# A change to a kernel

A Trainium2 kernel in raw Bass. Each change is traced through the code before it is run; then its result is given, and at the end why.

## The inputs

From the reference program:

~~~python
D_MODEL = 1024
BATCH = 1
SEQ = 256
DEPTH = 2
DEC_BATCH = 8
DEC_SEQ = 1
PAST_LEN = 2048
PAGE_SIZE = 128
N_MIXERS = 2
N_A = (DEPTH + 1) // 2
N_B = DEPTH // 2
GDN_HEADS = 8
GDN_DK = 128
GDN_DV = 128
CONV_W = 4
GDN_CHUNK = 64
GDN_CONV_DIM = GDN_HEADS * (2 * GDN_DK + GDN_DV)
GDN_PROJ = GDN_CONV_DIM + GDN_HEADS * GDN_DV + 2 * GDN_HEADS
ATT_HEADS = 8
KV_HEADS = 4
GROUP = ATT_HEADS // KV_HEADS
HEAD_DIM = D_MODEL // ATT_HEADS
ROT_DIM = HEAD_DIM // 4
ROPE_THETA = 500000.0
MOBA_BLOCK = 256
MOBA_TOPK = 3
Q_CHUNK = 16
ATT_PROJ = (ATT_HEADS + 2 * KV_HEADS) * HEAD_DIM
D_FF = 3584
N_EXPERTS = 8
TOP_K = 2
EPS = 1e-6
kernel_name = "hybrid_gdn_moba_decode_step"
~~~

The reference program's inputs, by name, type and shape:

~~~text
x_prompt: float32 [1, 256, 1024]
x_sample: float32 [8, 1, 1024]
state_conv: float32 [1, 8, 3, 3072]
state_delta: float32 [1, 8, 8, 128, 128]
cache_k: float32 [1, 160, 128, 4, 128]
cache_v: float32 [1, 160, 128, 4, 128]
page_table: int32 [8, 16]
norm_mix: float32 [2, 1024]
norm_ffn: float32 [2, 1024]
norm_final: float32 [1024]
gdn_w_in: float32 [1, 1024, 4112]
gdn_conv_w: float32 [1, 4, 3072]
gdn_a_log: float32 [1, 8]
gdn_dt_bias: float32 [1, 8]
gdn_o_norm: float32 [1, 128]
gdn_w_out: float32 [1, 1024, 1024]
att_w_in: float32 [1, 1024, 2048]
att_w_out: float32 [1, 1024, 1024]
ffn_w_gate: float32 [1, 1024, 3584]
ffn_w_up: float32 [1, 1024, 3584]
ffn_w_down: float32 [1, 3584, 1024]
moe_router: float32 [1, 1024, 8]
moe_w_gate: float32 [1, 8, 1024, 3584]
moe_w_up: float32 [1, 8, 1024, 3584]
moe_w_down: float32 [1, 8, 3584, 1024]
~~~

## The kernel

This version passes the check below. Parts that the changes do not touch are left out, as marked.

~~~python
from contextlib import ExitStack
import numpy as np
import concourse.bass as bass
from concourse import mybir
F32 = mybir.dt.float32
I32 = mybir.dt.int32
ALU = mybir.AluOpType
ACT = mybir.ActivationFunctionType
AX = mybir.AxisListType.X
P = 128
D = 1024
KT = D // P
NPR = 256
NS = 8
T = NPR + NS
TOK_TILES = ((0, P), (P, P), (NPR, NS))
H = 8
KVH = 4
DK = 128
CONV_W = 4
QKV = 3 * H
CH = 2
NI = CH * H
GRP = 4
NG = NI // GRP
LEVELS = 7
FT = 3584 // P
NE = 8
N_PAGES = 16
PAGE = 128
PPC = 8
BLOCKS = N_PAGES * PAGE // 256
TOPK = 3
ROT = 32
POS0 = N_PAGES * PAGE
SCALE = DK ** -0.5
EPS = 1e-6
BIG = 1e30
SLOTS = 8
SLOT = 4096
C_IN = 0
C_STATE = C_IN + 8
C_OUT = C_STATE + 2
C_GU = C_OUT + 2
C_DOWN = C_GU + FT // 2
C_AIN = C_DOWN + KT
C_K = C_AIN + 4
C_V = C_K + 2 * NS
C_AOUT = C_V + 2 * NS
C_MOE = C_AOUT + 2
MOE_CHUNKS = FT // 2 + KT
STORES = 6
assert C_MOE % SLOTS == 0
def fills_per_chunk(n):
    return 16 * (PPC if C_K <= n < C_AOUT else 1)
def full_value(n):
    return sum(fills_per_chunk(m) for m in range(n % SLOTS, n + 1, SLOTS))
def moe_fills(slot):
    return 16 * len(range(slot, MOE_CHUNKS, SLOTS))
CST = {}
_at = 0
for _name, _n in (("ident", P), ("ones", P), ("upper", P), ("causal", P), ("before", 64), ("eps", 2)):
    CST[_name] = (_at, _n)
    _at += _n
CST_N = _at
PRM = {}
_at = 0
for _name, _n in (("gain", 5 * KT), ("o_gain", 1), ("conv_w", QKV * CONV_W), ("a_log", H), ("dt_bias", H),
# ... lines 69 to 71 left out
PRM_N = _at
ROPE_N = ROT + 2 * T
def program(nc, x_in, cst_in, lmask_in, rope_in, prm_in, conv_in, table_in, gdn_in_w, state_in, gdn_out_w,
            ffn_gu, ffn_down, att_in_w, k_pages, v_pages, att_out_w, moe_gu, moe_down,
            y_out, convp_out, convs_out, deltap_out, deltas_out, kv_out):
    with ExitStack() as ctx:
        def sb(name, shape, dt=F32):
            return ctx.enter_context(nc.sbuf_tensor(name, shape, dt))
        def sem(name):
            return ctx.enter_context(nc.semaphore(name))
        ring = sb("ring", [P, SLOTS, SLOT])
        xT = sb("xT", [P, KT, T])
        hT = sb("hT", [P, KT, T])
        scr = sb("scr", [P, 48 * T])
        cst = sb("cst", [P, CST_N])
        prm = sb("prm", [P, PRM_N])
        conv_prev = sb("conv_prev", [P, QKV, CONV_W - 1, NS])
        raw = sb("raw", [P, 2, CONV_W - 1 + T])
        conv_last = sb("conv_last", [P, QKV, CONV_W - 1])
        conv_new = sb("conv_new", [P, QKV, NS])
        small = sb("small", [P, 768])
        table = sb("table", [1, NS * N_PAGES], I32)
        bank = [ctx.enter_context(nc.psum_tensor(f"bank{i}", [P, 512], F32))[:, :] for i in range(8)]
        def c_(name):
            a, n = CST[name]
            return cst[:, a:a + n]
        def p_(name):
            a, n = PRM[name]
            return prm[:, a:a + n]
        ident, ones, upper, causal = c_("ident"), c_("ones"), c_("upper"), c_("causal")
        before = c_("before").rearrange("p (i j) -> p i j", i=8)
        eps, eps_q = cst[:, CST["eps"][0]:CST["eps"][0] + 1], cst[:, CST["eps"][0] + 1:CST["eps"][0] + 2]
# ... lines 104 to 107 left out
        rms = raw[:, 0, CONV_W - 1:]
        def carve(base, at, *dims):
            n = int(np.prod(dims))
            v = base[:, at:at + n]
            if len(dims) == 2:
                v = v.rearrange("p (a b) -> p a b", b=dims[1])
            if len(dims) == 3:
                v = v.rearrange("p (a b c) -> p a b c", b=dims[1], c=dims[2])
            return v
# ... lines 117 to 121 left out
        core = ring[:, 4:8, :].rearrange("p s n -> p (s n)")
# ... lines 123 to 126 left out
        X = carve(core, 8192, NI, P)
        Z = carve(core, 10240, NI, P)
        Y = carve(core, 12288, NI, P)
# ... lines 130 to 138 left out
        sm_at = [0]
        def sm(*dims):
            v = carve(small, sm_at[0], *dims)
            sm_at[0] += int(np.prod(dims))
            return v
# ... lines 144 to 162 left out
        gate_b = carve(scr, FT * T, NE, T)
# ... lines 164 to 167 left out
        at = 16 * T + ROPE_N
# ... lines 169 to 193 left out
        den = carve(hflat, 1816, NS, H)
        bias_wide = scr[0:8, at - 1536:at - 512].rearrange("p (b n) -> p b n", b=8)
        r_at = FT * T + NE * T
        gate_d = carve(scr, r_at, NE, T)
        weighted = carve(scr, r_at + NE * T, 2, T)
        rl = sm(3, NE)
        rcmp = carve(scr, 0, 3 * NE, NE)
        req = carve(scr, 192, 3 * NE, NE)
        rrank = carve(scr, 384, 3, NE)
        rmax = carve(scr, 408, 3)
        rgate = carve(scr, 416, 3, NE)
        gT = scr[0:8, 448:448 + T]
        ring_full = [sem(f"ring_full{s}") for s in range(SLOTS)]
        x_loaded, prm_loaded, lmask_loaded, rope_loaded = sem("x_loaded"), sem("prm_loaded"), sem("lmask_loaded"), sem("rope_loaded")
        table_loaded = sem("table_loaded")
        stored = sem("stored")
        states_stored = sem("states_stored")
# ... lines 211 to 228 left out
            sem("sou"), sem("sout_ps"), sem("snew"))
        osq_done, osum, oroot, o_normed = sem("osq_done"), sem("osum"), sem("oroot"), sem("o_normed")
        outp, out_added = sem("outp"), sem("out_added")
        f_gate, f_up, f_silu, f_act, f_down, f_added = (sem(f"f_{n}") for n in ("gate", "up", "silu", "act", "down", "added"))
        m_gate, m_up, m_silu, m_act, m_down, m_added = (sem(f"m_{n}") for n in ("gate", "up", "silu", "act", "down", "added"))
        x_sum = sem("x_sum")
        aproj, aproj_sb, rot_ps, roped, v_ps, v_sb = sem("aproj"), sem("aproj_sb"), sem("rot_ps"), sem("roped"), sem("v_ps"), sem("v_sb")
        sc_ps, sc_max, sc_exp, p_sb, pT_ps, pT_sb, po_ps, po_sb = (
            sem("sc_ps"), sem("sc_max"), sem("sc_exp"), sem("p_sb"), sem("pT_ps"), sem("pT_sb"), sem("po_ps"), sem("po_sb"))
        k_read, l_sb, l_turned, st_red, st_turned, prod_done, lnew_ps, bias_done = (
            sem("k_read"), sem("l_sb"), sem("l_turned"), sem("st_red"), sem("st_turned"), sem("prod_done"), sem("lnew_ps"), sem("bias_done"))
        pn_arg, pn_exp, pnd_done, bias_ps, parg, pexp, den_ps, v_read, od_done = (
            sem("pn_arg"), sem("pn_exp"), sem("pnd_done"), sem("bias_ps"), sem("parg"), sem("pexp"), sem("den_ps"), sem("v_read"), sem("od_done"))
        aout, aout_added = sem("aout"), sem("aout_added")
        r_ps, r_arg, r_exp, r_gate, r_turned, r_diag, gb_ps, gb_sb = (
            sem("r_ps"), sem("r_arg"), sem("r_exp"), sem("r_gate"), sem("r_turned"), sem("r_diag"), sem("gb_ps"), sem("gb_sb"))
        mm = nc.tensor.matmul
        def tile4(n):
            return ring[:, n % SLOTS, :].rearrange("p (c k m) -> p c k m", c=4, k=KT)
        block = ctx.enter_context(nc.Block())
        @block.sync
        def _(sp):
# ... lines 251 to 272 left out
            def load(n, src, size=SLOT):
                slot_free(n)
                if 4 <= n - C_STATE < 8:
                    sp.wait_ge(core_done, 1)
                sp.dma_start(ring[:, n % SLOTS, 0:size], src).then_inc(ring_full[n % SLOTS], 16)
            for n in range(8):
                load(C_IN + n, gdn_in_w[n])
# ... lines 280 to 336 left out
        def _(pe):
            def arrived(n):
                pe.wait_ge(ring_full[n % SLOTS], full_value(n))
            def norm_sums(i):
                pe.wait_ge(squares, i + 1)
                for k in range(KT):
                    last = mm(bank[7][:, 0:T], ones, hT[:, k, :], start=(k == 0), stop=(k == KT - 1))
                last.then_inc(sum_sq, 1)
# ... lines 345 to 378 left out
            def turn(g, src):
                n = 2 * g + src
                if n >= 2:
                    pe.wait_ge(turned_sb, n - 1)
                for j in range(GRP):
                    i = GRP * g + j
                    c, h = i // H, i % H
                    last = nc.tensor.transpose(bank[6 + n % 2][:, P * j:P * (j + 1)],
                                               qkv[:, H * (1 + src) + h, P * c:P * (c + 1)], ident)
                last.then_inc(turned, 1)
# ... lines 389 to 517 left out
            def out_projection(first, src, src_ready, done, added):
                for d in range(KT):
                    if d % 4 == 0:
                        arrived(first + d // 4)
                    if d >= 4:
                        pe.wait_ge(added, d - 3)
                    for h in range(H):
                        if d == 0:
                            src_ready(h)
                        last = mm(bank[4 + d % 4][:, 0:T], tile4(first + d // 4)[:, d % 4, h, :], src[:, h, :],
                                  start=(h == 0), stop=(h == H - 1))
                    last.then_inc(done, 1)
            def o_ready(h):
                pe.wait_ge(o_normed, h + 1)
                if h == 0:
                    pe.wait_ge(o_sb, 4)
                    pe.wait_ge(s_sb, 4)
            out_projection(C_OUT, oT, o_ready, outp, out_added)
            def feed_forward(e, slot_of, wait_full, gate_s, up_s, act_s, down_s, added_s):
                for f in range(FT):
                    if f % 2 == 0:
                        wait_full(f // 2)
                    w = ring[:, slot_of(f // 2), :].rearrange("p (f u k m) -> p f u k m", f=2, u=2, k=KT)
                    pe.wait_ge(act_s, e * FT + f - 1) if not isinstance(e, int) or e * FT + f >= 2 else None
                    for u, s in ((0, gate_s), (1, up_s)):
                        for k in range(KT):
                            last = mm(bank[2 * (f % 2) + u][:, 0:T], w[:, f % 2, u, k, :], hT[:, k, :],
                                      start=(k == 0), stop=(k == KT - 1))
                        last.then_inc(s, 1)
                for d in range(KT):
                    wait_full(FT // 2 + d)
                    w = ring[:, slot_of(FT // 2 + d), 0:FT * P].rearrange("p (f m) -> p f m", m=P)
                    if not isinstance(e, int) or e * KT + d >= 3:
                        pe.wait_ge(added_s, e * KT + d - 2)
                    for f in range(FT):
                        if d == 0:
                            pe.wait_ge(act_s, e * FT + f + 1)
                        last = mm(bank[4 + d % 3][:, 0:T], w[:, f, :], aT[:, f, :], start=(f == 0), stop=(f == FT - 1))
                    last.then_inc(down_s, 1)
# ... lines 557 to 561 left out
            def rotate(c):
                pe.wait_ge(rope_loaded, 16)
                pe.wait_ge(aproj_sb, c + 1)
                if c >= 2:
                    pe.wait_ge(roped, c - 1)
                mm(bank[4 + c % 2][0:ROT, 0:T], rot_p, aq[:, c, :], start=True, stop=True).then_inc(rot_ps, 1)
# ... lines 568 to 586 left out
            def scores(h):
                if h >= 2:
                    pe.wait_ge(sc_max, h - 1)
                kv = 8 + h // 2
                mm(bank[h % 2][:, 0:P], aq[:, h, 0:P], aq[:, kv, 0:P], start=True, stop=True)
                mm(bank[h % 2][:, P:3 * P], aq[:, h, P:2 * P], aq[:, kv, 0:2 * P],
                   start=True, stop=True).then_inc(sc_ps, 1)
            def turn_probs(h):
                pe.wait_ge(p_sb, h + 1)
                if h >= 2:
                    pe.wait_ge(pT_sb, h - 1)
                for j in range(3):
                    last = nc.tensor.transpose(bank[2 + h % 2][:, P * j:P * (j + 1)], pr_s[:, h % 2, P * j:P * (j + 1)], ident)
                last.then_inc(pT_ps, 1)
            def values(h):
                pe.wait_ge(pT_sb, h + 1)
                pe.wait_ge(v_sb, 2)
                if h >= 2:
                    pe.wait_ge(po_sb, h - 1)
                b, kv = bank[4 + h % 2], h // 2
                mm(b[:, 0:P], v_tok[:, kv, :], pr_T[:, h % 2, 0:P], start=True, stop=True)
                mm(b[:, P:2 * P], v_tok[:, kv, :], pr_T[:, h % 2, P:2 * P], start=True, stop=False)
                mm(b[:, P:2 * P], v_tok[:, KVH + kv, :], pr_T[:, h % 2, 2 * P:3 * P],
                   start=False, stop=True).then_inc(po_ps, 1)
# ... lines 611 to 638 left out
            nc.tensor.transpose(bank[2][0:NS, 0:P], st_max, ident)
            nc.tensor.transpose(bank[2][0:NS, P:2 * P], st_sum, ident).then_inc(st_turned, 1)
            pe.wait_ge(bias_done, 1)
            pe.wait_ge(po_sb, H)
# ... lines 643 to 665 left out
            def att_ready(h):
                if h == 0:
                    pe.wait_ge(po_sb, H)
                    pe.wait_ge(od_done, 1)
# ... lines 670 to 673 left out
                for k in range(KT):
                    last = mm(bank[0][0:n, NE * i:NE * i + NE], hT[:, k, t0:t0 + n], router[:, k, :],
                              start=(k == 0), stop=(k == KT - 1))
            last.then_inc(r_ps, 1)
            pe.wait_ge(r_gate, 1)
            for i, (t0, n) in enumerate(TOK_TILES):
                last = nc.tensor.transpose(bank[1][0:NE, t0:t0 + n], rgate[0:n, i, :], ident[0:n, 0:n])
            last.then_inc(r_turned, 1)
            pe.wait_ge(r_diag, 1)
            for e in range(NE):
                if e >= 2:
                    pe.wait_ge(gb_sb, e - 1)
                mm(bank[2 + e % 2][:, 0:T], ones[0:NE, :], gate_d[0:NE, e, :], start=True, stop=True).then_inc(gb_ps, 1)
            pe.wait_ge(gb_sb, NE)
            def expert(e):
                def full(i):
                    s = i % SLOTS
                    pe.wait_ge(ring_full[s], e * moe_fills(s) + (full_value(C_MOE + s) + 16 * (i // SLOTS)))
                feed_forward(e, lambda i: i % SLOTS, full, m_gate, m_up, m_act, m_down, m_added)
            expert(0)
            with pe.Fori(1, NE) as e:
                expert(e)
            norm_sums(4)
        @block.scalar
        def _(act):
            steps = [0]
            def link(ins):
                steps[0] += 1
                ins.then_inc(act_link, 1)
                act.wait_ge(act_link, steps[0])
            A = nc.scalar.activation
            act.dma_start(xT[:, :, :], x_in).then_inc(x_loaded, 16)
            act.dma_start(cst[:, :], cst_in).then_inc(prm_loaded, 16)
            act.dma_start(prm[:, :], prm_in).then_inc(prm_loaded, 16)
# ... lines 708 to 710 left out
            def norm_root(i):
                act.wait_ge(sum_sq, i + 1)
                A(rms, bank[7][:, 0:T], ACT.Sqrt, bias=eps, scale=1.0 / D).then_inc(root, 1)
            act.wait_ge(consts_set, 1)
            norm_root(0)
            act.wait_ge(normed, KT)
            for c in range(QKV + 1):
                if c < QKV:
                    act.wait_ge(proj, c + 1)
                    if c >= 2:
                        act.wait_ge(conv_done, c - 1)
                        act.wait_ge(raw_saved, c - 1)
                    A(raw[:, c % 2, CONV_W - 1:], bank[c % 4][:, 0:T], ACT.Copy).then_inc(raw_ready, 1)
                if c >= 1:
                    act.wait_ge(conv_done, c)
                    A(qkv[:, c - 1, 0:NPR], qkv[:, c - 1, 0:NPR], ACT.Silu).then_inc(silu_done, 1)
            act.wait_ge(conv_s_done, 1)
            A(qkv[:, :, NPR:T], qkv[:, :, NPR:T], ACT.Silu).then_inc(silu_done, 1)
            for h in range(H):
                act.wait_ge(proj, QKV + h + 1)
                A(zT[:, h, :], bank[h % 4][:, 0:T], ACT.Silu).then_inc(z_ready, 1)
            for c in range(2 * H):
                act.wait_ge(qk_sum, c + 1)
                if c < H:
                    A(nrm[:, c, :], bank[c % 4][:, 0:T], ACT.Sqrt, bias=eps_q, scale=float(DK)).then_inc(qk_root, 1)
                else:
                    A(nrm[:, c, :], bank[c % 4][:, 0:T], ACT.Sqrt, bias=eps, scale=1.0).then_inc(qk_root, 1)
            act.wait_ge(gates_a, 1)
            A(beta, ba[:, :, 0:H], ACT.Exp, scale=-1.0)
            A(e_alog, p_("a_log"), ACT.Exp)
            link(A(t_exp, t_abs, ACT.Exp, scale=-1.0))
            A(t_exp, t_exp, ACT.Ln, bias=ones[:, 0:1]).then_inc(gates_e, 1)
            act.wait_ge(cum_sb, 1)
            A(neg_ecum, cum, ACT.Exp)
            A(e_end, e_end, ACT.Exp)
            A(ge_s[0:NS], gdec[0:NS, 2, :], ACT.Exp)
            A(to_end, to_end, ACT.Exp).then_inc(cum_exp, 1)
            def untuck(g):
                for src, dst in ((0, ktok), (1, vtok)):
                    n = 2 * g + src
                    act.wait_ge(turned, n + 1)
                    A(dst[:, GRP * g:GRP * (g + 1), :].rearrange("p i n -> p (i n)"), bank[6 + n % 2][:, :],
                      ACT.Copy).then_inc(turned_sb, 1)
            for g in range(NG):
                act.wait_ge(arg_done, g + 1)
                if g >= CH:
                    A(Y[:, GRP * (g - 2):GRP * (g - 1), :].rearrange("p i n -> p (i n)"), bank[0][:, :],
                      ACT.Exp).then_inc(ecum_row, 1)
                A(decT[:, g % 2, :], decT[:, g % 2, :], ACT.Exp).then_inc(dec_exp, 1)
                untuck(g)
            for c in range(CH):
                for g in range(2):
# ... lines 763 to 765 left out
                    A(oT[:, GRP * g:GRP * (g + 1), P * c:P * (c + 1)],
                      bank[6 + g][:, :].rearrange("p (h t) -> p h t", t=P), ACT.Copy).then_inc(o_sb, 1)
            for h in range(H):
                act.wait_ge(osum, h + 1)
                A(osq[:, h, :], bank[2 + h % 2][:, 0:T], ACT.Sqrt, bias=eps, scale=1.0 / DK).then_inc(oroot, 1)
            norm_root(1)
            def silus(e, gate_s, act_s, silu_s):
                for f in range(FT):
                    act.wait_ge(gate_s, e * FT + f + 1)
                    if not isinstance(e, int) or e * FT + f >= 2:
                        act.wait_ge(act_s, e * FT + f - 1)
                    A(sil[:, f % 2, :], bank[2 * (f % 2)][:, 0:T], ACT.Silu).then_inc(silu_s, 1)
            silus(0, f_gate, f_act, f_silu)
            norm_root(2)
            for c in range(16):
                act.wait_ge(aproj, c + 1)
                if c == 0:
                    act.dma_start(rope, rope_in).then_inc(rope_loaded, 16)
                A(aq[:, c, :], bank[c % 4][:, 0:T], ACT.Copy).then_inc(aproj_sb, 1)
            for t in range(CH):
                act.wait_ge(v_ps, t + 1)
                A(v_tok[:, KVH * t:KVH * (t + 1), :].rearrange("p i n -> p (i n)"), bank[6 + t][:, :],
                  ACT.Copy).then_inc(v_sb, 1)
            def p_exp(h):
                act.wait_ge(sc_max, h + 1)
                i, m = h % 2, 2 * (h % 2)
                A(pr_s[:, i, 0:P], pr_s[:, i, 0:P], ACT.Exp, bias=pmax[:, m:m + 1], accum_out=psums[:, m:m + 1])
                A(pr_s[:, i, P:3 * P], pr_s[:, i, P:3 * P], ACT.Exp, bias=pmax[:, m + 1:m + 2],
                  accum_out=psums[:, m + 1:m + 2]).then_inc(sc_exp, 1)
            def p_turned(h):
                act.wait_ge(pT_ps, h + 1)
                if h >= 2:
                    act.wait_ge(po_ps, h - 1)
                A(pr_T[:, h % 2, :], bank[2 + h % 2][:, 0:3 * P], ACT.Copy).then_inc(pT_sb, 1)
            def p_out(h):
                act.wait_ge(po_ps, h + 1)
                A(o_att[:, h, 0:NPR], bank[4 + h % 2][:, 0:NPR], ACT.Copy).then_inc(po_sb, 1)
            for i in range(H + 2):
                if i < H:
# ... lines 805 to 809 left out
            for i in range(2):
                act.wait_ge(k_read, NS * (i + 1))
                A(logit[:, 4 * i:4 * i + 4, :].rearrange("p b n -> p (b n)"), bank[6 + i][:, :], ACT.Copy).then_inc(l_sb, 1)
            act.wait_ge(pn_arg, 1)
            A(pn8, pn8, ACT.Exp).then_inc(pn_exp, 1)
            for i in range(2):
                act.wait_ge(parg, i + 1)
                A(prob[:, 4 * i:4 * i + 4, :], prob[:, 4 * i:4 * i + 4, :], ACT.Exp).then_inc(pexp, 1)
            norm_root(3)
            act.wait_ge(r_arg, 1)
            A(rgate, rgate, ACT.Exp).then_inc(r_exp, 1)
            for e in range(NE):
                act.wait_ge(gb_ps, e + 1)
                A(gate_b[:, e, :], bank[2 + e % 2][:, 0:T], ACT.Copy).then_inc(gb_sb, 1)
            silus(0, m_gate, m_act, m_silu)
            with act.Fori(1, NE) as e:
                silus(e, m_gate, m_act, m_silu)
            norm_root(4)
        @block.gpsimd
        def _(pool):
            steps = [0]
            def link(ins):
                steps[0] += 1
                ins.then_inc(pool_link, 1)
                pool.wait_ge(pool_link, steps[0])
            G = nc.gpsimd
            link(G.memset(raw[:, :, :], 0.0))
            link(G.memset(small[:, :], 0.0))
            G.memset(small[:, 766:767], 0.0).then_inc(consts_set, 1)
            for c in range(QKV):
                pool.wait_ge(raw_ready, c + 1)
                G.tensor_copy(conv_last[:, c, :], raw[:, c % 2, NPR:NPR + CONV_W - 1])
                G.tensor_copy(conv_new[:, c, :], raw[:, c % 2, NPR + CONV_W - 1:]).then_inc(raw_saved, 1)
            pool.wait_ge(raw_saved, QKV)
            pool.wait_ge(prm_loaded, 48)
            dst = qkv[:, :, NPR:T]
            tmp = nrm[:, 0, 0:QKV * NS].rearrange("p (c b) -> p c b", b=NS)
            wide_w = lambda j: conv_w[:, :, j:j + 1].to_broadcast([P, QKV, NS])
            link(G.tensor_tensor(dst, conv_prev[:, :, 0, :], wide_w(0), ALU.mult))
            for j in range(1, CONV_W):
                src = conv_prev[:, :, j, :] if j < CONV_W - 1 else conv_new[:, :, :]
                link(G.tensor_tensor(tmp, src, wide_w(j), ALU.mult))
                if j < CONV_W - 1:
                    link(G.tensor_tensor(dst, dst, tmp, ALU.add))
                else:
                    G.tensor_tensor(dst, dst, tmp, ALU.add).then_inc(conv_s_done, 1)
            pool.dma_start(convp_out, conv_last[:, :, :]).then_inc(stored, 16)
            pool.dma_start(convs_out[:, :, 0:CONV_W - 2, :], conv_prev[:, :, 1:, :]).then_inc(stored, 16)
            pool.dma_start(convs_out[:, :, CONV_W - 2, :], conv_new[:, :, :]).then_inc(stored, 16)
            pool.wait_ge(sread_ps, 1)
            pool.wait_ge(su_done, 1)
            for i in range(8):
                s = states[:, 8 * i:8 * i + 8, :]
                G.tensor_tensor(s, s, row_b[:, 1, 8 * i:8 * i + 8].unsqueeze(2).to_broadcast([P, 8, DK]),
                                ALU.mult).then_inc(sdecayed, 1)
            pool.wait_ge(st_sb, 1)
            for i in range(16):
                if i >= 2:
                    pool.wait_ge(sout_ps, i - 1)
                G.tensor_tensor(wide[:, i % 2, :].rearrange("p (a v) -> p a v", a=4),
                                kv_rows[:, 0, :].unsqueeze(1).to_broadcast([64, 4, DK]),
                                ident[0:64, 4 * i:4 * i + 4].unsqueeze(2).to_broadcast([64, 4, DK]),
                                ALU.mult).then_inc(st_sb, 1)
            pool.wait_ge(snew, 16)
            pool.dma_start(deltas_out, states[:, :, :]).then_inc(states_stored, 16)
            pool.wait_ge(s_sb, 4)
            pool.wait_ge(o_sb, 4)
            pool.dma_start(deltap_out, S_fin).then_inc(stored, 16)
            pool.wait_ge(stored, 64)
            pool.wait_ge(states_stored, 16)
            G.memset(small[:, 766:767], 0.0).then_inc(core_done, 1)
            pool.wait_ge(roped, 12)
            pool.wait_ge(aproj_sb, 16)
            pool.dma_start(kv_out, aq[:, 8:16, :]).then_inc(stored, 16)
            pool.wait_ge(normed, 5 * KT)
            pool.dma_start(y_out, hT[:, :, :]).then_inc(stored, 16)
        @block.vector
        def _(dve):
            steps = [0]
            def link(ins):
                steps[0] += 1
                ins.then_inc(dve_link, 1)
                dve.wait_ge(dve_link, steps[0])
            V = nc.vector
            def norm(i):
                V.tensor_tensor(hT[:, :, :], xT[:, :, :], xT[:, :, :], ALU.mult).then_inc(squares, 1)
                dve.wait_ge(root, i + 1)
                link(V.reciprocal(rms, rms))
                for k in range(KT):
                    V.scalar_tensor_tensor(out=hT[:, k, :], in0=xT[:, k, :], scalar=gain[:, i, k:k + 1], in1=rms,
                                           op0=ALU.mult, op1=ALU.mult).then_inc(normed, 1)
# ... lines 901 to 1064 left out
            def add_out(done, added):
                for d in range(KT):
                    dve.wait_ge(done, d + 1)
                    V.tensor_tensor(xT[:, d, :], xT[:, d, :], bank[4 + d % 4][:, 0:T], ALU.add).then_inc(added, 1)
                dve.wait_ge(added, KT)
            add_out(outp, out_added)
            norm(1)
            def gated(e, up_s, silu_s, act_s):
                for f in range(FT):
                    dve.wait_ge(silu_s, e * FT + f + 1)
                    dve.wait_ge(up_s, e * FT + f + 1)
                    V.tensor_tensor(aT[:, f, :], sil[:, f % 2, :], bank[2 * (f % 2) + 1][:, 0:T], ALU.mult)\
                        .then_inc(act_s, 1)
# ... lines 1078 to 1106 left out
            def p_scale(h):
                i, m = h % 2, 2 * (h % 2)
                dve.wait_ge(sc_exp, h + 1)
                link(V.reciprocal(prec[:, m:m + 2], psums[:, m:m + 2]))
                V.tensor_scalar(pr_s[:, i, 0:P], pr_s[:, i, 0:P], prec[:, m:m + 1], None, ALU.mult)
                V.tensor_scalar(pr_s[:, i, P:3 * P], pr_s[:, i, P:3 * P], prec[:, m + 1:m + 2], None, ALU.mult)\
                    .then_inc(p_sb, 1)
# ... lines 1114 to 1151 left out
            V.tensor_tensor(bias_wide, bias8.unsqueeze(1).to_broadcast([8, 8, P]),
                            ident[0:8, 0:8].unsqueeze(2).to_broadcast([8, 8, P]), ALU.mult).then_inc(bias_done, 1)
            V.scalar_tensor_tensor(out=pn8, in0=lnew, scalar=SCALE, in1=m8, op0=ALU.mult, op1=ALU.add).then_inc(pn_arg, 1)
            dve.wait_ge(pn_exp, 1)
            V.tensor_tensor(pnd[0:8], pn8.unsqueeze(2).to_broadcast([8, 8, 8]),
                            ident[0:8, 0:8].unsqueeze(1).to_broadcast([8, 8, 8]), ALU.mult).then_inc(pnd_done, 1)
            dve.wait_ge(bias_ps, 2)
            dve.wait_ge(l_sb, 2)
            for i in range(2):
                V.scalar_tensor_tensor(out=prob[:, 4 * i:4 * i + 4, :].rearrange("p b n -> p (b n)"),
                                       in0=logit[:, 4 * i:4 * i + 4, :].rearrange("p b n -> p (b n)"), scalar=SCALE,
                                       in1=bank[4 + i][:, :], op0=ALU.mult, op1=ALU.add).then_inc(parg, 1)
            link(V.tensor_copy(pnb.rearrange("p h b -> p (h b)"), bank[2][:, 256:320]))
            for i in range(2):
# ... lines 1166 to 1185 left out
            link(V.tensor_tensor(r4(req), other, own, ALU.is_equal))
            link(V.tensor_tensor(r4(req), r4(req), before.unsqueeze(1).to_broadcast([P, 3, NE, NE]), ALU.mult))
            link(V.tensor_tensor(rcmp, rcmp, req, ALU.add))
            link(V.tensor_reduce(rrank.rearrange("p t e -> p (t e)"), rcmp, AX, ALU.add))
            V.tensor_scalar(rrank, rrank, 1.5, None, ALU.is_lt)
            link(V.tensor_reduce(rmax, rl, AX, ALU.max))
            V.tensor_tensor(rgate, rl, rmax.unsqueeze(2).to_broadcast([P, 3, NE]), ALU.subtract).then_inc(r_arg, 1)
            dve.wait_ge(r_exp, 1)
            link(V.tensor_tensor(rgate, rgate, rrank, ALU.mult))
            link(V.tensor_reduce(rmax, rgate, AX, ALU.add))
            link(V.reciprocal(rmax, rmax))
            V.tensor_tensor(rgate, rgate, rmax.unsqueeze(2).to_broadcast([P, 3, NE]), ALU.mult).then_inc(r_gate, 1)
            dve.wait_ge(r_turned, 1)
            link(V.tensor_copy(gT, bank[1][0:NE, 0:T]))
            V.tensor_tensor(gate_d[0:NE], gT.unsqueeze(1).to_broadcast([NE, NE, T]),
                            ident[0:NE, 0:NE].unsqueeze(2).to_broadcast([NE, NE, T]), ALU.mult).then_inc(r_diag, 1)
            dve.wait_ge(gb_sb, NE)
            dve.wait_ge(stored, 16 * 5)
            def expert(e):
                gated(e, m_up, m_silu, m_act)
                for d in range(KT):
                    dve.wait_ge(m_down, e * KT + d + 1)
                    g = gate_b[:, e, :] if isinstance(e, int) else gate_b[:, bass.ds(e, 1), :].rearrange("p a t -> p (a t)")
                    V.tensor_tensor(weighted[:, d % 2, :], bank[4 + d % 3][:, 0:T], g, ALU.mult).then_inc(m_added, 1)
                    dve.wait_ge(m_added, e * KT + d + 1)
                    last = V.tensor_tensor(xT[:, d, :], xT[:, d, :], weighted[:, d % 2, :], ALU.add)
                last.then_inc(x_sum, 1)
                dve.wait_ge(x_sum, e + 1)
            expert(0)
            with dve.Fori(1, NE) as e:
                expert(e)
            norm(4)
def _constants():
    r = np.arange(P)
    c = {
        "ident": np.eye(P), "ones": np.ones((P, P)), "upper": r[:, None] <= r[None, :],
        "causal": np.where(r[None, :] <= r[:, None], 0.0, -BIG),
        "before": np.tile((np.arange(8)[None, :] < np.arange(8)[:, None]).reshape(1, 64), (P, 1)),
        "eps": np.tile(np.array([[EPS, EPS * DK]]), (P, 1)),
    }
    cst = np.concatenate([np.asarray(c[n], np.float32) for n in CST], axis=1)
    masks = []
    for level in range(LEVELS):
        s = 1 << level
        same = (r[:, None] // (2 * s)) == (r[None, :] // (2 * s))
        masks.append(same & ((r[:, None] // s) % 2 == 1) & ((r[None, :] // s) % 2 == 0))
    lmask = np.stack(masks, axis=1).reshape(P, LEVELS * P).astype(np.float32)
    half = ROT // 2
    rot = np.zeros((P, ROT), np.float32)
    rot[np.arange(half) + half, np.arange(half)] = -1.0
    rot[np.arange(half), np.arange(half) + half] = 1.0
    inv = np.power(np.float32(500000.0), -np.arange(half, dtype=np.float32) * np.float32(2.0 / ROT))
    pos = np.concatenate([np.arange(NPR), np.full(NS, POS0)]).astype(np.float32)
    ang = np.tile((pos[None, :] * inv[:, None]).astype(np.float32), (2, 1))
    rope = np.zeros((P, ROPE_N), np.float32)
    rope[:, :ROT] = rot
    rope[:ROT, ROT:ROT + T] = np.cos(ang)
    rope[:ROT, ROT + T:] = np.sin(ang)
    return cst, lmask, rope
def kernel(**inputs):
# ... lines 1246 to 1251 left out
    def columns(w, per_chunk):
        k, n = w.shape
        t = w.reshape(k // P, P, n // (P * per_chunk), per_chunk, P).transpose(2, 1, 3, 0, 4)
        return cont(t.reshape(t.shape[0], P, -1))
    def gate_up(g, u):
        e = g.shape[0]
        parts = [w.reshape(e, KT, P, FT // 2, 2, P).transpose(0, 3, 2, 4, 1, 5) for w in (g, u)]
        return cont(_np.stack(parts, axis=4)).reshape(e * (FT // 2), P, SLOT)
    def down(w):
        e = w.shape[0]
        return cont(w.reshape(e, FT, P, KT, P).transpose(0, 3, 2, 1, 4)).reshape(e * KT, P, FT * P)
# ... lines 1263 to 1267 left out
    prm = {
        "gain": gains.reshape(5, KT, P).transpose(2, 0, 1), "o_gain": a["gdn_o_norm"][0][:, None],
        "conv_w": a["gdn_conv_w"][0].reshape(CONV_W, QKV, P).transpose(2, 1, 0),
        "a_log": _np.tile(a["gdn_a_log"][0][None], (P, 1)), "dt_bias": _np.tile(a["gdn_dt_bias"][0][None], (P, 1)),
# ... lines 1272 to 1294 left out
    for name, v in given.items():
        arrays[f"in_{name}"] = cont(v)
        args.append(nc.dram_tensor(f"in_{name}", v.shape, _mybir.dt.from_np(v.dtype), kind="ExternalInput").ap())
    for name, shape in outs.items():
        args.append(nc.dram_tensor(f"out_{name}", shape, F32, kind="ExternalOutput").ap())
# ... lines 1300 to 1311 left out
~~~

## The check

Each version is built for the chip and then run in the instruction-level simulator with its race detector on. The run must end, and the outputs must be finite and agree with the reference within bounds. A version can fail by a data race, a semaphore race, a deadlock, NaN or inf, wrong values, a read of memory that it has not written, or a refusal by the build. The simulator fills memory that was never written with NaN and refuses most reads of bytes that still belong to an earlier tile.

## Change 1, to the kernel above

~~~diff
--- before.py
+++ after.py
@@ -49,6 +49,7 @@
 C_AOUT = C_V + 2 * NS
 C_MOE = C_AOUT + 2
 MOE_CHUNKS = FT // 2 + KT
+CAP = 96
 STORES = 6
 assert C_MOE % SLOTS == 0
 def fills_per_chunk(n):
@@ -59,7 +60,7 @@
     return 16 * len(range(slot, MOE_CHUNKS, SLOTS))
 CST = {}
 _at = 0
-for _name, _n in (("ident", P), ("ones", P), ("upper", P), ("causal", P), ("before", 64), ("eps", 2)):
+for _name, _n in (("ident", P), ("ones", P), ("upper", P), ("causal", P), ("before", 64), ("eps", 2), ("slot_no", CAP)):
     CST[_name] = (_at, _n)
     _at += _n
 CST_N = _at
@@ -91,6 +92,7 @@
         conv_new = sb("conv_new", [P, QKV, NS])
         small = sb("small", [P, 768])
         table = sb("table", [1, NS * N_PAGES], I32)
+        dense_flag = sb("dense_flag", [1, 1], I32)
         bank = [ctx.enter_context(nc.psum_tensor(f"bank{i}", [P, 512], F32))[:, :] for i in range(8)]
         def c_(name):
             a, n = CST[name]
@@ -197,11 +199,26 @@
         gate_d = carve(scr, r_at, NE, T)
         weighted = carve(scr, r_at + NE * T, 2, T)
         rl = sm(3, NE)
+        sm_at[0] = 0
+        rpos = sm(3, NE + 1)
+        rgate = sm(3, NE + 1)
+        rrank = sm(3, NE)
+        counts = sm(NE)
+        over = sm(1)
+        s_act = carve(scr, 0, FT, CAP)
+        at = FT * CAP
+        htok = carve(scr, at, 3, D); at += 3 * D
+        xe = carve(scr, at, KT, CAP); at += KT * CAP
+        pick = carve(scr, at, 3, CAP); at += 3 * CAP
+        pick_g = carve(scr, at, 3, CAP); at += 3 * CAP
+        spread = scr[0:CAP, at:at + T]; at += T
+        yeT = carve(scr, at, KT, CAP); at += KT * CAP
+        ye = scr[0:CAP, at:at + D]; at += D
+        s_sil = carve(scr, at, 2, CAP); at += 2 * CAP
+        assert at <= 48 * T
         rcmp = carve(scr, 0, 3 * NE, NE)
         req = carve(scr, 192, 3 * NE, NE)
-        rrank = carve(scr, 384, 3, NE)
         rmax = carve(scr, 408, 3)
-        rgate = carve(scr, 416, 3, NE)
         gT = scr[0:8, 448:448 + T]
         ring_full = [sem(f"ring_full{s}") for s in range(SLOTS)]
         x_loaded, prm_loaded, lmask_loaded, rope_loaded = sem("x_loaded"), sem("prm_loaded"), sem("lmask_loaded"), sem("rope_loaded")
@@ -232,6 +249,10 @@
         f_gate, f_up, f_silu, f_act, f_down, f_added = (sem(f"f_{n}") for n in ("gate", "up", "silu", "act", "down", "added"))
         m_gate, m_up, m_silu, m_act, m_down, m_added = (sem(f"m_{n}") for n in ("gate", "up", "silu", "act", "down", "added"))
         x_sum = sem("x_sum")
+        pos_ps, over_set, h_turned, h_tok = sem("pos_ps"), sem("over_set"), sem("h_turned"), sem("h_tok")
+        picked, gathered, xe_sb, yT_sb, y_turned, ye_sb, spread_ps, spread_sb, comb, comb_added = (
+            sem("picked"), sem("gathered"), sem("xe_sb"), sem("yT_sb"), sem("y_turned"), sem("ye_sb"), sem("spread_ps"),
+            sem("spread_sb"), sem("comb"), sem("comb_added"))
         aproj, aproj_sb, rot_ps, roped, v_ps, v_sb = sem("aproj"), sem("aproj_sb"), sem("rot_ps"), sem("roped"), sem("v_ps"), sem("v_sb")
         sc_ps, sc_max, sc_exp, p_sb, pT_ps, pT_sb, po_ps, po_sb = (
             sem("sc_ps"), sem("sc_max"), sem("sc_exp"), sem("p_sb"), sem("pT_ps"), sem("pT_sb"), sem("po_ps"), sem("po_sb"))
@@ -677,22 +698,114 @@
             last.then_inc(r_ps, 1)
             pe.wait_ge(r_gate, 1)
             for i, (t0, n) in enumerate(TOK_TILES):
-                last = nc.tensor.transpose(bank[1][0:NE, t0:t0 + n], rgate[0:n, i, :], ident[0:n, 0:n])
-            last.then_inc(r_turned, 1)
-            pe.wait_ge(r_diag, 1)
-            for e in range(NE):
-                if e >= 2:
-                    pe.wait_ge(gb_sb, e - 1)
-                mm(bank[2 + e % 2][:, 0:T], ones[0:NE, :], gate_d[0:NE, e, :], start=True, stop=True).then_inc(gb_ps, 1)
-            pe.wait_ge(gb_sb, NE)
-            def expert(e):
+                out = bank[0][0:n, 32 + NE * i:32 + NE * (i + 1)]
+                for j in range(i):
+                    mm(out, ones[:, 0:n], rrank[:, j, :], start=(j == 0), stop=False)
+                mm(out, upper[0:n, 0:n], rrank[0:n, i, :], start=(i == 0), stop=True)
+            for i, (t0, n) in enumerate(TOK_TILES):
+                last = mm(bank[0][0:1, 64:64 + NE], ones[0:n, 0:1], rrank[0:n, i, :], start=(i == 0), stop=(i == 2))
+            last.then_inc(pos_ps, 1)
+            for i, (t0, n) in enumerate(TOK_TILES):
+                for half in range(2):
+                    m = 2 * i + half
+                    if m >= 2:
+                        pe.wait_ge(h_tok, m - 1)
+                    for j in range(4):
+                        last = nc.tensor.transpose(bank[2 + half][0:n, P * j:P * (j + 1)],
+                                                   hT[:, 4 * half + j, t0:t0 + n], ident)
+                    last.then_inc(h_turned, 1)
+            pe.wait_ge(h_tok, 6)
+            def expert_full(e):
                 def full(i):
-                    s = i % SLOTS
-                    pe.wait_ge(ring_full[s], e * moe_fills(s) + (full_value(C_MOE + s) + 16 * (i // SLOTS)))
-                feed_forward(e, lambda i: i % SLOTS, full, m_gate, m_up, m_act, m_down, m_added)
-            expert(0)
-            with pe.Fori(1, NE) as e:
-                expert(e)
+                    sl = i % SLOTS
+                    pe.wait_ge(ring_full[sl], e * moe_fills(sl) + (full_value(C_MOE + sl) + 16 * (i // SLOTS)))
+                return full
+            def gather(e):
+                pe.wait_ge(picked, e + 1)
+                for half in range(2):
+                    for j in range(4):
+                        k = 4 * half + j
+                        for i, (t0, n) in enumerate(TOK_TILES):
+                            last = mm(bank[6 + half][:, CAP * j:CAP * (j + 1)], htok[0:n, i, P * k:P * (k + 1)],
+                                      pick[0:n, i, :], start=(i == 0), stop=(i == 2))
+                    last.then_inc(gathered, 1)
+            def turn_y(e):
+                pe.wait_ge(yT_sb, e * KT + KT)
+                pe.wait_ge(xe_sb, 2 * e + 4)
+                for half in range(2):
+                    for j in range(4):
+                        last = nc.tensor.transpose(bank[6 + half][0:CAP, P * j:P * (j + 1)], yeT[:, 4 * half + j, :], ident)
+                    last.then_inc(y_turned, 1)
+            def combine(e, d):
+                if d == 0:
+                    pe.wait_ge(ye_sb, 2 * e + 2)
+                if d >= 2:
+                    pe.wait_ge(comb_added, e * KT + d - 1)
+                mm(bank[6 + d % 2][:, 0:T], ye[:, P * d:P * (d + 1)], spread, start=True, stop=True).then_inc(comb, 1)
+            def sparse_expert(e, first):
+                full = expert_full(e)
+                for f in range(FT):
+                    if not first:
+                        if f == 4:
+                            turn_y(e - 1)
+                        if 8 <= f < 8 + KT:
+                            combine(e - 1, f - 8)
+                    if f == 18:
+                        if not first:
+                            pe.wait_ge(comb_added, e * KT)
+                        for i, (t0, n) in enumerate(TOK_TILES):
+                            last = nc.tensor.transpose(bank[6][0:CAP, t0:t0 + n], pick_g[0:n, i, :], ident[0:n, 0:n])
+                        last.then_inc(spread_ps, 1)
+                    if f % 2 == 0:
+                        full(f // 2)
+                    if f == 0:
+                        pe.wait_ge(xe_sb, 2 * e + 2)
+                    w = ring[:, (f // 2) % SLOTS, :].rearrange("p (f u k m) -> p f u k m", f=2, u=2, k=KT)
+                    if not first or f >= 2:
+                        pe.wait_ge(m_act, e * FT + f - 1)
+                    for u, sm_ in ((0, m_gate), (1, m_up)):
+                        for k in range(KT):
+                            last = mm(bank[2 * (f % 2) + u][:, 0:CAP], w[:, f % 2, u, k, :], xe[:, k, :],
+                                      start=(k == 0), stop=(k == KT - 1))
+                        last.then_inc(sm_, 1)
+                for d in range(KT):
+                    if d == 2:
+                        pe.wait_ge(spread_sb, e + 1)
+                        gather(e + 1)
+                    full(FT // 2 + d)
+                    w = ring[:, (FT // 2 + d) % SLOTS, 0:FT * P].rearrange("p (f m) -> p f m", m=P)
+                    if not first or d >= 2:
+                        pe.wait_ge(yT_sb, e * KT + d - 1)
+                    for f in range(FT):
+                        if d == 0:
+                            pe.wait_ge(m_act, e * FT + f + 1)
+                        last = mm(bank[4 + d % 2][:, 0:CAP], w[:, f, :], s_act[:, f, :], start=(f == 0), stop=(f == FT - 1))
+                    last.then_inc(m_down, 1)
+            def dense_expert(e):
+                feed_forward(e, lambda i: i % SLOTS, expert_full(e), m_gate, m_up, m_act, m_down, m_added)
+            pe.wait_ge(over_set, 1)
+            dense = pe.value_load(dense_flag[0:1, 0:1], min_val=0, max_val=1)
+            with pe.If(dense == 0):
+                gather(0)
+                sparse_expert(0, True)
+                with pe.Fori(1, NE) as e:
+                    sparse_expert(e, False)
+                turn_y(NE - 1)
+                for d in range(KT):
+                    combine(NE - 1, d)
+            with pe.Else():
+                for i, (t0, n) in enumerate(TOK_TILES):
+                    last = nc.tensor.transpose(bank[1][0:NE, t0:t0 + n], rgate[0:n, i, 0:NE], ident[0:n, 0:n])
+                last.then_inc(r_turned, 1)
+                pe.wait_ge(r_diag, 2)
+                for e in range(NE):
+                    if e >= 2:
+                        pe.wait_ge(gb_sb, e - 1)
+                    mm(bank[2 + e % 2][:, 0:T], ones[0:NE, :], gate_d[0:NE, e, :], start=True, stop=True).then_inc(gb_ps, 1)
+                pe.wait_ge(gb_sb, NE)
+                dense_expert(0)
+                with pe.Fori(1, NE) as e:
+                    dense_expert(e)
             norm_sums(4)
         @block.scalar
         def _(act):
@@ -817,13 +930,63 @@
                 A(prob[:, 4 * i:4 * i + 4, :], prob[:, 4 * i:4 * i + 4, :], ACT.Exp).then_inc(pexp, 1)
             norm_root(3)
             act.wait_ge(r_arg, 1)
-            A(rgate, rgate, ACT.Exp).then_inc(r_exp, 1)
-            for e in range(NE):
-                act.wait_ge(gb_ps, e + 1)
-                A(gate_b[:, e, :], bank[2 + e % 2][:, 0:T], ACT.Copy).then_inc(gb_sb, 1)
-            silus(0, m_gate, m_act, m_silu)
-            with act.Fori(1, NE) as e:
-                silus(e, m_gate, m_act, m_silu)
+            A(rgate[:, :, 0:NE], rgate[:, :, 0:NE], ACT.Exp).then_inc(r_exp, 1)
+            for i, (t0, n) in enumerate(TOK_TILES):
+                for half in range(2):
+                    m = 2 * i + half
+                    act.wait_ge(h_turned, m + 1)
+                    A(htok[0:n, i, 512 * half:512 * (half + 1)], bank[2 + half][0:n, :], ACT.Copy).then_inc(h_tok, 1)
+            def take_gathered(e):
+                for half in range(2):
+                    act.wait_ge(gathered, 2 * e + half + 1)
+                    A(xe[:, 4 * half:4 * half + 4, :].rearrange("p k n -> p (k n)"), bank[6 + half][:, 0:4 * CAP],
+                      ACT.Copy).then_inc(xe_sb, 1)
+            def take_turned(e):
+                for half in range(2):
+                    act.wait_ge(y_turned, 2 * e + half + 1)
+                    if not isinstance(e, int) or e > 0:
+                        act.wait_ge(comb, e * KT)
+                    A(ye[:, 512 * half:512 * (half + 1)], bank[6 + half][0:CAP, :], ACT.Copy).then_inc(ye_sb, 1)
+            def sparse_expert(e, first):
+                for f in range(FT):
+                    if f == 4 and not first:
+                        if isinstance(e, int):
+                            take_turned(e - 1)
+                        else:
+                            for half in range(2):
+                                act.wait_ge(y_turned, 2 * e + half - 1)
+                                A(ye[:, 512 * half:512 * (half + 1)], bank[6 + half][0:CAP, :], ACT.Copy).then_inc(ye_sb, 1)
+                    if f == 18:
+                        act.wait_ge(spread_ps, e + 1)
+                        if not first:
+                            act.wait_ge(comb, e * KT)
+                        A(spread, bank[6][0:CAP, 0:T], ACT.Copy).then_inc(spread_sb, 1)
+                    act.wait_ge(m_gate, e * FT + f + 1)
+                    if not first or f >= 2:
+                        act.wait_ge(m_act, e * FT + f - 1)
+                    A(s_sil[:, f % 2, :], bank[2 * (f % 2)][:, 0:CAP], ACT.Silu).then_inc(m_silu, 1)
+                for d in range(KT):
+                    if d == 2:
+                        take_gathered(e + 1)
+                    act.wait_ge(m_down, e * KT + d + 1)
+                    if not first and d == 0:
+                        act.wait_ge(y_turned, 2 * e)
+                    A(yeT[:, d, :], bank[4 + d % 2][:, 0:CAP], ACT.Copy).then_inc(yT_sb, 1)
+            act.wait_ge(over_set, 1)
+            dense = act.value_load(dense_flag[0:1, 0:1], min_val=0, max_val=1)
+            with act.If(dense == 0):
+                take_gathered(0)
+                sparse_expert(0, True)
+                with act.Fori(1, NE) as e:
+                    sparse_expert(e, False)
+                take_turned(NE - 1)
+            with act.Else():
+                for e in range(NE):
+                    act.wait_ge(gb_ps, e + 1)
+                    A(gate_b[:, e, :], bank[2 + e % 2][:, 0:T], ACT.Copy).then_inc(gb_sb, 1)
+                silus(0, m_gate, m_act, m_silu)
+                with act.Fori(1, NE) as e:
+                    silus(e, m_gate, m_act, m_silu)
             norm_root(4)
         @block.gpsimd
         def _(pool):
@@ -1189,19 +1352,51 @@
             link(V.tensor_reduce(rrank.rearrange("p t e -> p (t e)"), rcmp, AX, ALU.add))
             V.tensor_scalar(rrank, rrank, 1.5, None, ALU.is_lt)
             link(V.tensor_reduce(rmax, rl, AX, ALU.max))
-            V.tensor_tensor(rgate, rl, rmax.unsqueeze(2).to_broadcast([P, 3, NE]), ALU.subtract).then_inc(r_arg, 1)
+            V.tensor_tensor(rgate[:, :, 0:NE], rl, rmax.unsqueeze(2).to_broadcast([P, 3, NE]), ALU.subtract).then_inc(r_arg, 1)
             dve.wait_ge(r_exp, 1)
-            link(V.tensor_tensor(rgate, rgate, rrank, ALU.mult))
-            link(V.tensor_reduce(rmax, rgate, AX, ALU.add))
+            rg = rgate[:, :, 0:NE]
+            link(V.tensor_tensor(rg, rg, rrank, ALU.mult))
+            link(V.tensor_reduce(rmax, rg, AX, ALU.add))
             link(V.reciprocal(rmax, rmax))
-            V.tensor_tensor(rgate, rgate, rmax.unsqueeze(2).to_broadcast([P, 3, NE]), ALU.mult).then_inc(r_gate, 1)
-            dve.wait_ge(r_turned, 1)
-            link(V.tensor_copy(gT, bank[1][0:NE, 0:T]))
-            V.tensor_tensor(gate_d[0:NE], gT.unsqueeze(1).to_broadcast([NE, NE, T]),
-                            ident[0:NE, 0:NE].unsqueeze(2).to_broadcast([NE, NE, T]), ALU.mult).then_inc(r_diag, 1)
-            dve.wait_ge(gb_sb, NE)
+            V.tensor_tensor(rg, rg, rmax.unsqueeze(2).to_broadcast([P, 3, NE]), ALU.mult).then_inc(r_gate, 1)
+            dve.wait_ge(pos_ps, 1)
+            link(V.memset(rpos, -1.0))
+            V.tensor_tensor(rpos[:, 0:2, 0:NE], bank[0][:, 32:32 + 2 * NE].rearrange("p (i e) -> p i e", i=2), rrank[:, 0:2, :],
+                            ALU.mult)
+            V.tensor_tensor(rpos[0:NS, 2, 0:NE], bank[0][0:NS, 32 + 2 * NE:32 + 3 * NE], rrank[0:NS, 2, :], ALU.mult)
+            link(V.tensor_copy(counts[0:1, :], bank[0][0:1, 64:64 + NE]))
+            V.tensor_scalar(rpos[:, :, 0:NE], rpos[:, :, 0:NE], -1.0, None, ALU.add)
+            link(V.tensor_reduce(over[0:1, :], counts[0:1, :], AX, ALU.max))
+            V.tensor_scalar(dense_flag[:, :], over[0:1, :], CAP + 0.5, None, ALU.is_gt).then_inc(over_set, 1)
+            dve.wait_ge(over_set, 1)
             dve.wait_ge(stored, 16 * 5)
-            def expert(e):
+            def pick_tokens(e):
+                for i, (t0, n) in enumerate(TOK_TILES):
+                    at_e = e if isinstance(e, slice) else bass.ds(e, 1)
+                    V.tensor_scalar(pick_g[0:n, i, :], c_("slot_no")[0:n], rpos[0:n, i, at_e], rgate[0:n, i, at_e],
+                                    ALU.is_equal, ALU.mult)
+                    last = V.tensor_scalar(pick[0:n, i, :], c_("slot_no")[0:n], rpos[0:n, i, at_e], None, ALU.is_equal)
+                last.then_inc(picked, 1)
+            def add_combined(e, d):
+                dve.wait_ge(comb, e * KT + d + 1)
+                V.tensor_tensor(xT[:, d, :], xT[:, d, :], bank[6 + d % 2][:, 0:T], ALU.add).then_inc(comb_added, 1)
+            def sparse_expert(e, first):
+                for f in range(FT):
+                    if not first and 8 <= f < 8 + KT:
+                        dve.wait_ge(comb, e * KT + (f - 8 + 1 - KT))
+                        if f == 8:
+                            dve.wait_ge(comb_added, (e - 1) * KT)
+                        V.tensor_tensor(xT[:, f - 8, :], xT[:, f - 8, :], bank[6 + f % 2][:, 0:T], ALU.add)\
+                            .then_inc(comb_added, 1)
+                    if f == 22:
+                        dve.wait_ge(spread_ps, e + 1)
+                        dve.wait_ge(gathered, 2 * e + 2)
+                        pick_tokens(e + 1)
+                    dve.wait_ge(m_silu, e * FT + f + 1)
+                    dve.wait_ge(m_up, e * FT + f + 1)
+                    V.tensor_tensor(s_act[:, f, :], s_sil[:, f % 2, :], bank[2 * (f % 2) + 1][:, 0:CAP], ALU.mult)\
+                        .then_inc(m_act, 1)
+            def dense_expert(e):
                 gated(e, m_up, m_silu, m_act)
                 for d in range(KT):
                     dve.wait_ge(m_down, e * KT + d + 1)
@@ -1211,9 +1406,25 @@
                     last = V.tensor_tensor(xT[:, d, :], xT[:, d, :], weighted[:, d % 2, :], ALU.add)
                 last.then_inc(x_sum, 1)
                 dve.wait_ge(x_sum, e + 1)
-            expert(0)
-            with dve.Fori(1, NE) as e:
-                expert(e)
+            dense = dve.value_load(dense_flag[0:1, 0:1], min_val=0, max_val=1)
+            with dve.If(dense == 0):
+                pick_tokens(0)
+                sparse_expert(0, True)
+                with dve.Fori(1, NE) as e:
+                    sparse_expert(e, False)
+                for d in range(KT):
+                    add_combined(NE - 1, d)
+                dve.wait_ge(comb_added, NE * KT)
+            with dve.Else():
+                dve.wait_ge(r_turned, 1)
+                V.tensor_copy(gT, bank[1][0:NE, 0:T]).then_inc(r_diag, 1)
+                dve.wait_ge(r_diag, 1)
+                V.tensor_tensor(gate_d[0:NE], gT.unsqueeze(1).to_broadcast([NE, NE, T]),
+                                ident[0:NE, 0:NE].unsqueeze(2).to_broadcast([NE, NE, T]), ALU.mult).then_inc(r_diag, 1)
+                dve.wait_ge(gb_sb, NE)
+                dense_expert(0)
+                with dve.Fori(1, NE) as e:
+                    dense_expert(e)
             norm(4)
 def _constants():
     r = np.arange(P)
@@ -1221,7 +1432,7 @@
         "ident": np.eye(P), "ones": np.ones((P, P)), "upper": r[:, None] <= r[None, :],
         "causal": np.where(r[None, :] <= r[:, None], 0.0, -BIG),
         "before": np.tile((np.arange(8)[None, :] < np.arange(8)[:, None]).reshape(1, 64), (P, 1)),
-        "eps": np.tile(np.array([[EPS, EPS * DK]]), (P, 1)),
+        "eps": np.tile(np.array([[EPS, EPS * DK]]), (P, 1)), "slot_no": np.tile(np.arange(CAP)[None], (P, 1)),
     }
     cst = np.concatenate([np.asarray(c[n], np.float32) for n in CST], axis=1)
     masks = []
~~~

### Trace

1. Hunks in order.
   - `CAP = 96` is added, and `slot_no` adds 96 columns to `cst`. `dense_flag` is [1,1] int32.
   - `small` is carved again from 0: `rpos` 27, `rgate` 27, `rrank` 24, `counts` 8, `over` 1.
   - `scr` gets `s_act`, `htok`, `xe`, `pick`, `pick_g`, `spread`, `yeT`, `ye`, `s_sil`. `rrank` and `rgate` leave `scr`.
   - Fourteen semaphores are added.
   - PE: positions and counts go into bank 0, `hT` is turned through banks 2 and 3, then a branch holds the sparse or the dense experts.
   - ACT: `htok` copies, then the same branch. DVE: positions, flag, then the branch. `_constants`: `slot_no`.

2. Offsets in `scr` (48*264 = 12672 words).
   - `s_act` 0..2688, `htok` 2688..5760, `xe` ..6528, `pick` ..6816, `pick_g` ..7104.
   - `spread` ..7368, `yeT` ..8136, `ye` ..9160, `s_sil` ..9352. The assert holds.
   - SBUF growth is under 100 words per partition.

3. Do the positions come out right?
   - `upper[k, m]` is true for k <= m, so the matmul gives an inclusive count, and earlier tiles are added through `ones[:, 0:n]`.
   - The three groups in bank 0 follow one another, each complete before the next `start`. A cleared bit harms only an open group, as the Trainium skill's PSUM page says.
   - DVE multiplies by `rrank` and subtracts 1. Unchosen tokens get -1, and column 8 becomes -1 from the memset and is not shifted. No slot number 0..95 matches.
   - `rpos` is ordered by the `link` on `counts`, the next `link`, and `over_set` before `pick_tokens`.

4. `gather(8)` in the last trip uses column 8 of `rgate`, which the printed router code never writes. Is that uninitialised? `link(G.memset(small[:, :], 0.0))` wrote all of `small` first, and later stage values may remain. A finite one times a zero comparison gives zero, and the gathered result is not used. Lines 144 to 162 hide the exact old occupants.

5. Sparse handshakes, first trip (e=0).
   - DVE `pick_tokens(0)` sets `picked` 1. PE `gather(0)` sets `gathered` 2. ACT sets `xe_sb` 2. PE at f=0 waits for 2.
   - At f=18 PE turns `pick_g` into bank 6 (`spread_ps` 1), after ACT has emptied bank 6, since `xe_sb` 2 was waited for. ACT sets `spread_sb` 1.
   - DVE at f=22 waits `spread_ps` 1 and `gathered` 2 before overwriting `pick` and `pick_g`. PE at d=2 waits `spread_sb` 1 and `picked` 2. No cycle is present.

6. Middle trip (e=3).
   - `turn_y(2)` at f=4 waits `yT_sb` 24 and `xe_sb` 8; `take_gathered(3)` brings the latter to 8.
   - ACT at f=4 waits `y_turned` 2*3+half-1 = 5, then 6, which matches.
   - `combine(2, 0)` at f=8 waits `ye_sb` 6. DVE at f=8 waits `comb` 24+1-8 = 17, and PE issues it before the gate matmuls of f=8.
   - `combine(2, 2)` waits `comb_added` 17, given at DVE f=8. At f=18 PE waits `comb_added` 24, reached at DVE f=15.
   - `spread` is overwritten after `comb` 24; `yeT` at d=0 after `y_turned` 6. These close.

7. Last trip (e=7) and tail.
   - `gather(8)` waits `picked` 9, given at f=22 of e=7. `turn_y(7)` waits `xe_sb` 18: two per expert for 0..8 gives 18.
   - DVE `add_combined(7, d)` waits `comb` 57..64, then `comb_added` 64 before `norm(4)`.
   - `m_gate`, `m_up`, `m_act` and `m_down` still rise by 28, 28, 28 and 8 per expert. The deciding lines of `slot_free` and `load_expert` are left out.

8. Bank sharing at entry. Banks 2 and 3 hold the turned `hT`, and PE waits `h_tok` 6 before the experts. Bank 0 is read by DVE before `over_set`, which PE awaits. Operand rules: GpSimd gets no PSUM operand, `value_load` follows `over_set` on each of the three engines, and `tensor_scalar` takes two fp32 pointer scalars.

9. Dense branch. DVE copies `gT`, increments `r_diag` to 1 and waits; the second operation makes it 2, and PE waits for 2. The two increments come from one queue in order, separated by the wait.

10. Who else uses `scr` 2688..5760 when ACT writes `htok`?
   - Pool issues `pool.dma_start(kv_out, aq[:, 8:16, :]).then_inc(stored, 16)`.
   - `at = 16 * T + ROPE_N` indicates sixteen `aq` rows of T from the start of `scr`, then `rope`; the `aq` line itself is left out.
   - So `aq[:, 8:16]` spans 8*264 = 2112 to 4224. `htok[:, 0]` is 2688..3712 and `htok[:, 1]` is 3712..4736. The overlap is 2688..4224.

11. Is the store's read finished before `A(htok[0:n, i, ...], bank[2 + half]...)`?
   - ACT waits `h_turned`. PE reaches it after `r_gate`, and `r_gate` follows the DVE router chain.
   - The only printed wait on the fifth store is `dve.wait_ge(stored, 16 * 5)`. It stands after `dve.wait_ge(over_set, 1)`.
   - `h_turned` depends only on `r_gate`, `pos_ps` and `h_tok`, all free of that wait. ACT can write all six halves while DVE still stands at `stored` 80.
   - Pool's own issue conditions (`roped` 12, `aproj_sb` 16) order the start of the store, not its end. The Trainium skill's DMA page says only the full semaphore count shows a DMA finished.

12. Did the old code have the same exposure? It put `rcmp`, `req`, `rrank`, `rmax`, `rgate` and `gT` in 0..712, below 2112, and `gate_b` from 28*264 = 7392. Its first write over `aq[:, 8:16]` was `aT`, after the wait on 80. The new `s_act`, reaching 2688, stays behind that wait. `htok` alone precedes it, and it does so on both branches.

13. Weighing. The sparse handshakes and banks close. The `htok` copies on ACT overwrite source bytes of the `kv_out` DMA with no completion wait between them. The likely first failure is a data race in SBUF. What remains open is the unseen `aq` offset, or a wait on `stored` in a left-out line.

Verdict before the run: it fails with a data race (chance of passing: 15 in 100).

### Result

The version failed with a data race.

~~~text
RaceCondition: Single-core race (core 0)
WRITE(scr) without proper synchronization with prior op READ(scr) that updates stored to 80, but this WRITE only waited on stored >= 64. The prior op is SDMA packets on SWDGE queue 0 (qPoolDynamic) engines 0,1,2,3,4,5,6,7,8,9,10,11,12,13,14,15 (#5 on engine 0).
Prior Instruction I-9669 :  PL DMACopy wait:S[aproj_sb]>=16 out=[dt.float32@out_kv_set:[[2112, 128], [1, 2112]]] in=[dt.float32@scr_set+2112:[[12672, 128], [1, 2112]]] queue=qPoolDynamic mode=Copy oob_is_err=True cce_op=AluOpType.bypass single_packet=False ant_dge_precooked=False  update:S[stored]+=16
Current Instruction I-8922 : ACT Activation wait:S[h_turned]>=1 out=[dt.float32@scr_set+2688:[[12672, 128], [1, 512]]] in=[dt.float32@bank2_set:[[512, 128], [1, 512]], 0, 1, 0] func=ActivationFunctionType.Copy  update:S[h_tok]++1
~~~

## Trying a fix

Step 11 found this. `I-8922` is ACT's first `htok` copy at `scr` 2688, ordered only after `stored` 64. `I-9669` is the `kv_out` store reading 2112 to 4224, finished at 80. ACT must wait for 80 before copying; DVE's wait guards only its own writes.

~~~diff
--- before.py
+++ after.py
@@ -932,4 +932,5 @@
             act.wait_ge(r_arg, 1)
             A(rgate[:, :, 0:NE], rgate[:, :, 0:NE], ACT.Exp).then_inc(r_exp, 1)
+            act.wait_ge(stored, 16 * 5)
             for i, (t0, n) in enumerate(TOK_TILES):
                 for half in range(2):
~~~

All six `htok` copies now follow the full count of the fifth store, on both branches. That store needs only `roped` 12, `aproj_sb` 16 and Pool's earlier work, so the wait adds no cycle; `y_out`, the sixth store, comes after it. The DVE wait stays for `s_act`. The remaining risk is a fault hidden behind this one: register waits in the loops, the reused `small` columns, or column 8 of `rgate`. Chance of passing: 77 in 100.

The patched version passed the check.

The message names the first copy; the second and third, at words 3200 to 3712 and 3712 to 4224, overlap the store's source as well. The pass shows that the missing wait was the only fault the check stopped at; the patched version was not run on a chip. The patch cures it. The last three copies, from word 4224 on, share no word with the store and wait because they stand behind the others on ACT. "DVE's wait guards only its own writes" is false: `pick_tokens(0)` follows that wait, so `picked`, `gathered` and ACT's `xe` copies follow it too. The same wait on PE before the `hT` transposes would also serve.

## Why change 1 failed

The rule is the Trainium skill's on DMA: only the full increment shows that the DMA is done. Before the change, the printed router tensors lay in words 0 to 712 or from 7392 up (`gate_b`, `gate_d`), clear of the store's source, and DVE's expert work came after its own wait.

On a chip nothing orders the two, so `kv_out` could carry `htok` values. The store is issued well before the router, so a late read is timing dependent; not run.

The trace in hindsight. Steps 10 and 11 decided it. One detail of step 11 is false: "depends only on `r_gate`, `pos_ps` and `h_tok`". PE increments `pos_ps` and never waits on it; only DVE does. `h_turned` hangs on `r_gate` and `h_tok`, and the conclusion stands. Step 4 is false in saying that `gather(8)` uses column 8 of `rgate`: it reads `pick`, which is made from `rpos` alone. `pick_tokens(8)` reads that column for `pick_g`, and nothing reads `pick_g` after it.

Step 10 inferred the `aq` offset, whose own line is left out; the message's `scr_set+2112` confirms it. Step 13's open doubt about an unseen wait on `stored` is settled by "only waited on stored >= 64". Step 12's statement about `aT` also rests on a left-out line. The sparse handshakes of steps 5 to 7 recount correctly, and the patched version's pass agrees with them.

To carry over. When a change carves a new buffer over scratch that an earlier DMA still reads, check that each write over those bytes is ordered after that DMA's read, as by a wait for its full semaphore count. The wait may stand on the writing engine or on an engine that it waits for; a wait on another engine covers only what that engine orders afterwards.
